# Next-layer weight loads and modulation tasks moved into the last MoE expert, with most layer-1 modulation computed on TensorE

A Trainium2 kernel in Tile, reviewed for correctness before it was run.

## The reference

~~~python
import jax, jax.numpy as jnp
from jax import lax
import numpy as np
D_MODEL = 1024
BATCH = 1
SEQ = 256
DEPTH = 2
HEAD_DIM = 64
D_MIX = D_MODEL
RET_HEADS = 4
GMLP_GROUPS = 4
NSA_HEADS = 8
NSA_KV_HEADS = 2
NSA_GROUP = NSA_HEADS // NSA_KV_HEADS
RET_WIDTH = RET_HEADS * HEAD_DIM
GMLP_WIDTH = GMLP_GROUPS * HEAD_DIM
NSA_WIDTH = NSA_HEADS * HEAD_DIM
KV_WIDTH = NSA_KV_HEADS * HEAD_DIM
N_BRANCH = 3
RET_CHUNK = 128
GMLP_CHUNK = 128
CMP_LEN = 32
CMP_STRIDE = 16
CMP_HIDDEN = 128
SEL_BLOCK = 64
SEL_TOPK = 8
WINDOW = 512
NSA_Q_BLOCK = 64
ROPE_THETA = 10000.0
N_EXPERTS = 16
N_EXPERT_GROUPS = 4
EXPERTS_PER_GROUP = N_EXPERTS // N_EXPERT_GROUPS
EXPERT_TOPK = 2
D_EXPERT = 512
NORM_EPS = 1e-6
NEG_INF = -1e30
FORCE_SCORE = 1e4
IN_SPLITS = (RET_WIDTH, RET_WIDTH, RET_WIDTH, RET_WIDTH, GMLP_WIDTH, GMLP_WIDTH, NSA_WIDTH,
             KV_WIDTH, KV_WIDTH, KV_WIDTH, KV_WIDTH, KV_WIDTH, KV_WIDTH, NSA_HEADS * N_BRANCH)
N_IN = sum(IN_SPLITS)
kernel_name = "hybrid_retention_gmlp_nsa_grouped_moe"
def rms_norm(x, g):
    xf = x.astype(jnp.float32)
    y = xf * lax.rsqrt(jnp.mean(xf * xf, axis=-1, keepdims=True) + NORM_EPS)
    return (y * g.astype(jnp.float32)).astype(x.dtype)
def layer_norm(x, g):
    xf = x.astype(jnp.float32)
    mu = jnp.mean(xf, axis=-1, keepdims=True)
    var = jnp.mean(jnp.square(xf - mu), axis=-1, keepdims=True)
    return ((xf - mu) * lax.rsqrt(var + NORM_EPS) * g.astype(jnp.float32)).astype(x.dtype)
def rope(x, pos):
    half = x.shape[-1] // 2
    inv_freq = jnp.power(ROPE_THETA, -jnp.arange(half, dtype=jnp.float32) / half)
    ang = pos.astype(jnp.float32)[..., None] * inv_freq
    cos = jnp.cos(ang)[:, :, None, :]
    sin = jnp.sin(ang)[:, :, None, :]
    xf = x.astype(jnp.float32)
    x1, x2 = xf[..., :half], xf[..., half:]
    return jnp.concatenate([x1 * cos - x2 * sin, x1 * sin + x2 * cos], axis=-1).astype(x.dtype)
def retention(q, k, v, g, pos, norm_g):
    B, S, H, d = q.shape
    C = RET_CHUNK
    nC = S // C
    dt = q.dtype
    q = rope(q, pos)
    k = rope(k, pos) * (d ** -0.5)
    log_gamma = jnp.log1p(-jnp.power(2.0, -5.0 - jnp.arange(H, dtype=jnp.float32)))
    idx = jnp.arange(C, dtype=jnp.float32)
    diff = idx[:, None] - idx[None, :]
    decay_in = jnp.where(diff >= 0, jnp.exp(jnp.maximum(diff, 0.0)[None] * log_gamma[:, None, None]), 0.0).astype(dt)
    decay_q = jnp.exp((idx + 1.0)[:, None] * log_gamma[None]).astype(dt)
    decay_k = jnp.exp((C - 1.0 - idx)[:, None] * log_gamma[None]).astype(dt)
    decay_chunk = jnp.exp(C * log_gamma).astype(dt)
    qc = q.reshape(B, nC, C, H, d).swapaxes(0, 1)
    kc = k.reshape(B, nC, C, H, d).swapaxes(0, 1)
    vc = v.reshape(B, nC, C, H, d).swapaxes(0, 1)
    def step(state, qkv):
        qb, kb, vb = qkv
        inner = jnp.einsum('bnhd,bmhd->bhnm', qb, kb) * decay_in
        o = jnp.einsum('bhnm,bmhe->bnhe', inner, vb)
        o = o + jnp.einsum('bnhd,bhde->bnhe', qb, state) * decay_q[None, :, :, None]
        state = state * decay_chunk[None, :, None, None] + jnp.einsum('bmhd,bmhe->bhde', kb * decay_k[None, :, :, None], vb)
        return state, o
    state0 = jnp.zeros((B, H, d, d), dt)
    _, o = lax.scan(step, state0, (qc, kc, vc))
    o = rms_norm(o.swapaxes(0, 1).reshape(B, S, H, d), norm_g)
    return o.reshape(B, S, H * d) * jax.nn.silu(g)
def chunked_spatial_gating(u, v, ln_g, w_s, b_s):
    B, S, _ = u.shape
    nC = S // GMLP_CHUNK
    u = jax.nn.gelu(u)
    v = layer_norm(jax.nn.gelu(v), ln_g)
    vc = v.reshape(B, nC, GMLP_CHUNK, GMLP_GROUPS, HEAD_DIM)
    causal = jnp.tril(jnp.ones((GMLP_CHUNK, GMLP_CHUNK), dtype=bool))
    w = jnp.where(causal[None], w_s, 0.0)
    s = jnp.einsum('gts,bnsgc->bntgc', w, vc) + b_s.T[None, None, :, :, None]
    return u * s.reshape(B, S, GMLP_WIDTH)
def compress_blocks(kv, pe, w1, w2):
    B, S, G, d = kv.shape
    chunks = kv.reshape(B, S // CMP_STRIDE, CMP_STRIDE, G, d)
    blocks = jnp.concatenate([chunks[:, :-1], chunks[:, 1:]], axis=2)
    h = jax.nn.gelu(jnp.einsum('bnlgd,ldh->bngh', blocks + pe[None, None, :, None, :], w1))
    return jnp.einsum('bngh,hd->bngd', h, w2)
def masked_softmax(s, mask):
    p = jax.nn.softmax(jnp.where(mask, s.astype(jnp.float32), NEG_INF), axis=-1)
    return p * mask
def native_sparse_attention(q, kc_raw, vc_raw, ks, vs, kw, vw, gate_logits, pos,
                            q_norm_g, k_norm_g, pe_k, pe_v, w1_k, w2_k, w1_v, w2_v):
    B, S, H, d = q.shape
    G, R = NSA_KV_HEADS, NSA_GROUP
    dt = q.dtype
    scale = d ** -0.5
    q = rope(rms_norm(q, q_norm_g), pos)
    kc = compress_blocks(kc_raw, pe_k, w1_k, w2_k)
    vc = compress_blocks(vc_raw, pe_v, w1_v, w2_v)
    kc = rope(rms_norm(kc, k_norm_g[0]), pos[:, CMP_LEN - 1::CMP_STRIDE])
    ks = rope(rms_norm(ks, k_norm_g[1]), pos)
    kw = rope(rms_norm(kw, k_norm_g[2]), pos)
    n_cmp = kc.shape[1]
    n_sel = S // SEL_BLOCK
    top_n = min(SEL_TOPK, n_sel)
    cmp_start = jnp.arange(n_cmp) * CMP_STRIDE
    cmp_end = cmp_start + CMP_LEN - 1
    sel_start = jnp.arange(n_sel) * SEL_BLOCK
    overlap = ((cmp_start[:, None] < sel_start[None] + SEL_BLOCK) & (cmp_start[:, None] + CMP_LEN > sel_start[None])).astype(jnp.float32)
    ks_blk = ks.reshape(B, n_sel, SEL_BLOCK, G, d).transpose(0, 3, 1, 2, 4)
    vs_blk = vs.reshape(B, n_sel, SEL_BLOCK, G, d).transpose(0, 3, 1, 2, 4)
    kw_pad = jnp.pad(kw, ((0, 0), (WINDOW, 0), (0, 0), (0, 0)))
    vw_pad = jnp.pad(vw, ((0, 0), (WINDOW, 0), (0, 0), (0, 0)))
    gates = jax.nn.sigmoid(gate_logits.reshape(B, S, G, R, N_BRANCH))
    n_blk = S // NSA_Q_BLOCK
    q_blocks = q.reshape(B, n_blk, NSA_Q_BLOCK, G, R, d).swapaxes(0, 1)
    g_blocks = gates.reshape(B, n_blk, NSA_Q_BLOCK, G, R, N_BRANCH).swapaxes(0, 1)
    b_ix = jnp.arange(B)[:, None, None, None]
    g_ix = jnp.arange(G)[None, :, None, None]
    sel_off = jnp.arange(SEL_BLOCK)
    win_off = jnp.arange(NSA_Q_BLOCK + WINDOW) - WINDOW
    j = jnp.arange(n_sel)
    def block(args):
        i, qb, gb = args
        t = i * NSA_Q_BLOCK + jnp.arange(NSA_Q_BLOCK)
        s_c = jnp.einsum('bqgrd,bngd->bgrqn', qb, kc) * scale
        p_c = masked_softmax(s_c, cmp_end[None, :] <= t[:, None])
        o_c = jnp.einsum('bgrqn,bngd->bqgrd', p_c.astype(dt), vc)
        imp = jnp.einsum('bgrqn,nj->bgqj', p_c, overlap)
        cur = t // SEL_BLOCK
        forced = (j[None] == 0) | (j[None] == cur[:, None]) | (j[None] == cur[:, None] - 1)
        allowed = sel_start[None] <= t[:, None]
        score = jnp.where(forced, FORCE_SCORE, jnp.where(allowed, imp, -1.0))
        _, idx = lax.top_k(score, top_n)
        k_g = ks_blk[b_ix, g_ix, idx]
        v_g = vs_blk[b_ix, g_ix, idx]
        tok = idx[..., None] * SEL_BLOCK + sel_off
        m_s = (tok <= t[None, None, :, None, None]).reshape(B, G, 1, NSA_Q_BLOCK, top_n * SEL_BLOCK)
        s_s = jnp.einsum('bqgrd,bgqkld->bgrqkl', qb, k_g).reshape(B, G, R, NSA_Q_BLOCK, top_n * SEL_BLOCK) * scale
        p_s = masked_softmax(s_s, m_s).reshape(B, G, R, NSA_Q_BLOCK, top_n, SEL_BLOCK)
        o_s = jnp.einsum('bgrqkl,bgqkld->bqgrd', p_s.astype(dt), v_g)
        start = i * NSA_Q_BLOCK
        k_w = lax.dynamic_slice_in_dim(kw_pad, start, NSA_Q_BLOCK + WINDOW, axis=1)
        v_w = lax.dynamic_slice_in_dim(vw_pad, start, NSA_Q_BLOCK + WINDOW, axis=1)
        spos = start + win_off
        m_w = (spos[None] <= t[:, None]) & (t[:, None] - spos[None] < WINDOW) & (spos[None] >= 0)
        s_w = jnp.einsum('bqgrd,bsgd->bgrqs', qb, k_w) * scale
        p_w = masked_softmax(s_w, m_w)
        o_w = jnp.einsum('bgrqs,bsgd->bqgrd', p_w.astype(dt), v_w)
        return gb[..., 0:1] * o_c + gb[..., 1:2] * o_s + gb[..., 2:3] * o_w
    out = lax.map(block, (jnp.arange(n_blk), q_blocks, g_blocks))
    return out.swapaxes(0, 1).reshape(B, S, H * d)
def grouped_moe(h, router_w, router_b, w_gate, w_up, w_down):
    B, S, D = h.shape
    probs = jax.nn.softmax((h @ router_w).astype(jnp.float32), axis=-1)
    sel = (probs + router_b.astype(jnp.float32)).reshape(B, S, N_EXPERT_GROUPS, EXPERTS_PER_GROUP)
    group_score = jnp.sum(lax.top_k(sel, EXPERT_TOPK)[0], axis=-1)
    best_group = jnp.argmax(group_score, axis=-1)
    in_group = (best_group[..., None] == jnp.arange(N_EXPERT_GROUPS))[..., None]
    sel = jnp.where(in_group, sel, NEG_INF).reshape(B, S, N_EXPERTS)
    _, top_idx = lax.top_k(sel, EXPERT_TOPK)
    top_w = jnp.take_along_axis(probs, top_idx, axis=-1)
    top_w = top_w / jnp.sum(top_w, axis=-1, keepdims=True)
    gates = jnp.einsum('bske,bsk->bse', jax.nn.one_hot(top_idx, N_EXPERTS, dtype=jnp.float32), top_w).astype(h.dtype)
    out = jnp.zeros_like(h)
    for e in range(N_EXPERTS):
        a = jax.nn.silu(h @ w_gate[e]) * (h @ w_up[e])
        out = out + (gates[..., e:e + 1] * a) @ w_down[e]
    return out
def setup_inputs(seed: int = 0) -> dict:
    key = jax.random.key(seed)
    ks = jax.random.split(key, 32)
    f32 = jnp.float32
    nrm = lambda k, shape, s: jax.random.normal(k, shape, f32) * s
    L = DEPTH
    return {
        "x": nrm(ks[0], (BATCH, SEQ, D_MODEL), 1.0),
        "c": nrm(ks[1], (BATCH, D_MODEL), 1.0),
        "positions": (jnp.arange(SEQ, dtype=jnp.int32)[None, :] + jax.random.randint(ks[2], (BATCH, 1), 0, 1024, dtype=jnp.int32)),
        "ada_w": nrm(ks[3], (L, D_MODEL, 6 * D_MODEL), 0.5 * D_MODEL ** -0.5),
        "ada_b": nrm(ks[4], (L, 6 * D_MODEL), 0.02),
        "norm_mix_g": 1.0 + nrm(ks[5], (L, D_MODEL), 0.05),
        "norm_ffn_g": 1.0 + nrm(ks[6], (L, D_MODEL), 0.05),
        "w_in": nrm(ks[7], (L, D_MODEL, N_IN), D_MODEL ** -0.5),
        "w_out": nrm(ks[8], (L, D_MIX, D_MODEL), D_MIX ** -0.5),
        "ret_norm_g": 1.0 + nrm(ks[9], (L, RET_HEADS, HEAD_DIM), 0.05),
        "gmlp_ln_g": 1.0 + nrm(ks[10], (L, GMLP_WIDTH), 0.05),
        "gmlp_ws": nrm(ks[11], (L, GMLP_GROUPS, GMLP_CHUNK, GMLP_CHUNK), GMLP_CHUNK ** -0.5),
        "gmlp_b": 1.0 + nrm(ks[12], (L, GMLP_GROUPS, GMLP_CHUNK), 0.05),
        "nsa_q_norm_g": 1.0 + nrm(ks[13], (L, HEAD_DIM), 0.05),
        "nsa_k_norm_g": 1.0 + nrm(ks[14], (L, N_BRANCH, HEAD_DIM), 0.05),
        "cmp_pe_k": nrm(ks[15], (L, CMP_LEN, HEAD_DIM), 0.1),
        "cmp_pe_v": nrm(ks[16], (L, CMP_LEN, HEAD_DIM), 0.1),
        "cmp_w1_k": nrm(ks[17], (L, CMP_LEN, HEAD_DIM, CMP_HIDDEN), (CMP_LEN * HEAD_DIM) ** -0.5),
        "cmp_w2_k": nrm(ks[18], (L, CMP_HIDDEN, HEAD_DIM), CMP_HIDDEN ** -0.5),
        "cmp_w1_v": nrm(ks[19], (L, CMP_LEN, HEAD_DIM, CMP_HIDDEN), (CMP_LEN * HEAD_DIM) ** -0.5),
        "cmp_w2_v": nrm(ks[20], (L, CMP_HIDDEN, HEAD_DIM), CMP_HIDDEN ** -0.5),
        "router_w": nrm(ks[21], (D_MODEL, N_EXPERTS), D_MODEL ** -0.5),
        "router_b": nrm(ks[22], (N_EXPERTS,), 0.01),
        "moe_w_gate": nrm(ks[23], (L, N_EXPERTS, D_MODEL, D_EXPERT), D_MODEL ** -0.5),
        "moe_w_up": nrm(ks[24], (L, N_EXPERTS, D_MODEL, D_EXPERT), D_MODEL ** -0.5),
        "moe_w_down": nrm(ks[25], (L, N_EXPERTS, D_EXPERT, D_MODEL), D_EXPERT ** -0.5),
    }
def reference(x, c, positions, ada_w, ada_b, norm_mix_g, norm_ffn_g, w_in, w_out,
              ret_norm_g, gmlp_ln_g, gmlp_ws, gmlp_b, nsa_q_norm_g, nsa_k_norm_g,
              cmp_pe_k, cmp_pe_v, cmp_w1_k, cmp_w2_k, cmp_w1_v, cmp_w2_v,
              router_w, router_b, moe_w_gate, moe_w_up, moe_w_down):
    B, S, _ = x.shape
    offsets = [int(o) for o in np.cumsum(IN_SPLITS)[:-1]]
    for l in range(DEPTH):
        mod = jax.nn.silu(c) @ ada_w[l] + ada_b[l]
        sh1, sc1, g1, sh2, sc2, g2 = [m[:, None, :] for m in jnp.split(mod, 6, axis=-1)]
        h = rms_norm(x, norm_mix_g[l]) * (1.0 + sc1) + sh1
        z = h @ w_in[l]
        rq, rk, rv, rg, gu, gv, nq, kc, vc, kse, vse, kwi, vwi, gl = jnp.split(z, offsets, axis=-1)
        head = lambda a, n: a.reshape(B, S, n, HEAD_DIM)
        y_ret = retention(head(rq, RET_HEADS), head(rk, RET_HEADS), head(rv, RET_HEADS), rg, positions, ret_norm_g[l])
        y_gmlp = chunked_spatial_gating(gu, gv, gmlp_ln_g[l], gmlp_ws[l], gmlp_b[l])
        y_nsa = native_sparse_attention(
            head(nq, NSA_HEADS), head(kc, NSA_KV_HEADS), head(vc, NSA_KV_HEADS),
            head(kse, NSA_KV_HEADS), head(vse, NSA_KV_HEADS), head(kwi, NSA_KV_HEADS), head(vwi, NSA_KV_HEADS),
            gl, positions, nsa_q_norm_g[l], nsa_k_norm_g[l],
            cmp_pe_k[l], cmp_pe_v[l], cmp_w1_k[l], cmp_w2_k[l], cmp_w1_v[l], cmp_w2_v[l])
        y = jnp.concatenate([y_ret, y_gmlp, y_nsa], axis=-1) @ w_out[l]
        x = x + g1 * y
        h2 = rms_norm(x, norm_ffn_g[l]) * (1.0 + sc2) + sh2
        x = x + g2 * grouped_moe(h2, router_w, router_b, moe_w_gate[l], moe_w_up[l], moe_w_down[l])
    return x
_drawn_inputs = setup_inputs
def setup_inputs(seed=0):
    import zlib
    import numpy as np
    out = dict(_drawn_inputs(seed))
    spreads = {}
    factors = {'gmlp_ln_g': 2.721,
     'nsa_q_norm_g': 3.568,
     'nsa_k_norm_g': 8.0,
     'cmp_pe_k': 3.745,
     'ret_norm_g': 3.321,
     'cmp_pe_v': 2.71,
     'gmlp_b': 3.292}
    for name, (base, spread) in spreads.items():
        noise = np.random.default_rng([zlib.crc32(name.encode()), seed]).standard_normal(out[name].shape)
        drawn = base * np.exp(spread * noise) if base else spread * noise
        out[name] = __import__('jax').numpy.asarray(drawn.astype(out[name].dtype))
    for name, factor in factors.items():
        out[name] = (out[name] * factor).astype(out[name].dtype)
    return out
~~~

## The kernel before

This version passed the check below.

Parts that the change does not touch are left out, as marked.

~~~python
import contextlib
import numpy as np
import concourse.bass as bass
import concourse.tile as tile
from concourse import mybir
from concourse.masks import make_identity
F32 = mybir.dt.float32
F32R = mybir.dt.float32r
BF16 = mybir.dt.bfloat16
I32 = mybir.dt.int32
AF = mybir.ActivationFunctionType
OP = mybir.AluOpType
AX = mybir.AxisListType
PSUM = bass.MemoryType.PSUM
L = 2
S = 256
NE = 16
CAP = 64
RING = 11
RES = 13
ND = 4
CAB = (((0, 2, 15), (0, 0, 16)), ((2, 4, 4), (0, 2, 8), (2, 4, 15), (0, 0, 16)))
TB = 1
PEV = ((3,), ())
LK = 2
F1 = True
F2 = False
ENG4 = (mybir.EngineType.PE, mybir.EngineType.Activation, mybir.EngineType.DVE, mybir.EngineType.SP)
NOVF = 7
OVE = 8
CAB0 = (0, 0)
OFL = LFL = True
GROUPS = (1, 0, 2, 3)
EORD = (0, 1, 2, 3)
WARM = (1, 6)
WV = (0, 1, 5)
NPA = ("0011", "0011")
S4P = ("00000000", "01111111")
WP = (3, 3)
TASKV = ((2, 3, 4, 5), (2, 3, 4, 5))
XRA = ((1, 1), (1, 0))
XSV = ((1, 1), (1, 0))
ADB = "D"
LAG = (0, 0, 1, 3)
FIRST = "a0 00 a1 10 a2 20 a3 a4 01 a5 11 a6 21 a7"
RETJ = (0, 1)
EPS = 1e-6
OVF = True
NEG = -1e30
GK = 2.0 * float(np.sqrt(2.0 / np.pi))
TWO_PI = 2.0 * float(np.pi)
C1 = 6.28125
C2 = 0.0019350051879882812
C3 = TWO_PI - C1 - C2
ORDER = ["s3 cmp s5 a01.0 a01.1 a01.2 a01.3 s4 a02.0 a02.1 o1 o0 a02.2 a02.3 a10.0 a10.1 a10.2 a10.3".split(),
         "s0 s1 s2 cmp s3 a11.0 a11.1 s5 a11.2 a11.3 s4 a12.0 a12.1 o1 o0 a12.2 a12.3".split()]
FILL = [["00000000", "00000000", "10101010", "10100000", "00", "21212121", "2222000000000000", 0],
        ["01010101", "01010101", "00000000", "00101010", "00", "10101010", "2222000000000000", 0, "000000000000000000000000"]]
SM = {}
_o = 0
for _n, _w in (("adab", 48), ("gmix", 8), ("gffn", 8), ("pe", 32), ("retg", 2), ("lng", 2),
               ("qkg", 4), ("w2", 128), ("cT", 8)):
    SM[_n] = (_o, _w)
    _o += _w
SMW = _o
def trunk(tc, I, out):
    nc = tc.nc
    P = 128
    V, A, G, T, Y = nc.vector, nc.scalar, nc.gpsimd, nc.tensor, nc.sync
    import contextlib
    ctx = contextlib.ExitStack()
    with ctx:
        cp = ctx.enter_context(tc.tile_pool(name="cp", bufs=1))
        ring = ctx.enter_context(tc.tile_pool(name="ring", bufs=RING))
        ps = ctx.enter_context(tc.tile_pool(name="ps", bufs=8, space=PSUM))
        up = ctx.enter_context(tc.tile_pool(name="up", bufs=1))
        NB = {"b8": 2, "c6": 2, "f4": 3, "t2": 7, "k1": 7, "wh": 5}
        def tl(cls, shape, name, dt=F32):
            return up.tile([P] + shape, dt, tag=cls, name=name, bufs=NB[cls])
        def sml(shape, name, dt=F32, bufs=1):
            return up.tile([P] + shape, dt, tag="s_" + name, name=name, bufs=bufs)
        def bank(tag="W", name="pw"):
            return ps.tile([P, 512], F32, tag=tag if ND else "b", name=name, bufs=(ND if tag == "D" else 8 - ND))
        def slot(src, name="slot"):
            n = src.shape[-1]
            t = ring.tile([P, 2048], F32, tag="slot", name=name)
            Y.dma_start(t[:, :n], src)
            return t
        def slots(src, name="slot"):
            n = src.shape[-1] // 2
            return [slot(src[:, n * i:n * i + n], name) for i in range(2)]
        sm = [cp.tile([P, SMW], F32, name=f"sm{l}") for l in range(L)]
        xT = cp.tile([P, 8, S], F32, name="xT")
# ... lines 94 to 96 left out
        ident = cp.tile([P, P], F32, name="ident")
        make_identity(nc, ident)
        epsc = cp.tile([P, 3], F32, name="epsc")
        G.memset(epsc[:, 0:1], EPS)
        G.memset(epsc[:, 1:2], 64.0 * EPS)
        G.memset(epsc[:, 2:3], 1.0)
        onesd = cp.tile([P, P], F32, name="onesd")
        G.memset(onesd, 1.0 / 1024)
        def sigm(out, x, scale=-1.0):
            A.activation(out, x, AF.Exp, scale=scale)
            A.activation(out, out, AF.Ln, bias=epsc[:, 2:3])
            A.activation(out, out, AF.Exp, scale=-1.0)
        def gelu(out, x, shape):
# ... lines 110 to 122 left out
        fr = cp.tile([P, 2], F32, name="fr")
# ... lines 124 to 126 left out
        sb_ = cp.tile([P, 1024], F32, name="sb_")
        sigm(sb_, cb_)
        V.tensor_tensor(sb_, sb_, cb_, op=OP.mult)
        sT = cp.tile([P, 8], F32, name="sT")
        scol = cp.tile([P, 8, 32], F32, name="scol")
        sel2 = cp.tile([P, 2], F32, name="sel2")
# ... lines 133 to 137 left out
        cosT = cp.tile([P, S], F32, name="cosT")
        sinT = cp.tile([P, S], F32, name="sinT")
        ang = tl("k1", [S], "ang")
        V.tensor_copy(ang, pi)
        V.tensor_scalar(ang, ang, fr[:, 0:1], None, op0=OP.mult)
        kf = tl("k1", [S], "kf")
        V.tensor_scalar(kf, ang, 1.0 / TWO_PI, 12582912.0, op0=OP.mult, op1=OP.add)
        V.tensor_scalar(kf, kf, -12582912.0, None, op0=OP.add)
        for cst in (C1, C2, C3):
            V.scalar_tensor_tensor(ang, kf, -cst, ang, op0=OP.mult, op1=OP.add)
        V.tensor_scalar(ang, ang, 3.1415925, -3.1415925, op0=OP.min, op1=OP.max)
        def angles(after):
            with tc.issue_after(after):
                A.activation(sinT, ang, AF.Sin, scale=fr[:, 1:2])
                sin_ = A.activation(cosT, ang, AF.Sin, scale=0.5)
            V.tensor_tensor(cosT, cosT, cosT, op=OP.mult)
            V.tensor_scalar(cosT, cosT, -2.0, 1.0, op0=OP.mult, op1=OP.add)
            with tc.issue_after(sin_.ins):
                return exp_ln_tables()
        mods = [cp.tile([P, 48], F32, name=f"mod{l}") for l in range(L)]
        def load_ada(l, q, s):
            return slots(I["adaw"][l, q, s], "adaslot")
        def ada_half(l, q, k, w):
            d = slice(16 * q + 2 * k, 16 * q + 2 * k + 2)
            mv_, ab_ = mods[l][:, d], smv(l, "adab")[:, d]
            for b in range(2):
                wb = w[:, 1024 * b:1024 * b + 1024]
                V.scalar_tensor_tensor(wb, wb, 1.0, sb_, op0=OP.mult, op1=OP.mult, accum_out=mv_[:, b:b + 1])
            V.tensor_tensor(mv_, mv_, ab_, op=OP.add)
        def ada_tasks(l, v, ws):
            ws = [w for p_ in ws for w in p_]
            if v not in PEV[l]:
                return [lambda k=k: ada_half(l, v // 2, 4 * (v % 2) + k, ws[k]) for k in range(4)]
            st = []
            tag = "W" if v in WV else "D"
            def step(k):
                if k == 0:
                    st.append(bank(tag, "pad"))
                for kk in range(2):
                    for hf in range(2):
                        j = 32 * (2 * kk + hf)
                        T.matmul(st[0][j:j + 32, :], scol[:, 2 * k + kk, :], ws[k][:, 1024 * kk + 512 * hf:1024 * kk + 512 * hf + 512],
                                 start=k == 0, stop=k == 3, skip_group_check=True)
                if k == 3:
                    pc = tl("t2", [512], "pc")
                    A.copy(pc, st[0])
                    pt = bank(tag, "pad2")
                    for i in range(4):
                        T.matmul(pt[:, 2 * i:2 * i + 2], pc[:, P * i:P * i + P], sel2, start=True, stop=True)
                    V.tensor_tensor(mod(l, v).rearrange("p (h i) -> p h i", h=2), pt[:, :8].rearrange("p (i h) -> p h i", h=2),
                                    smv(l, "adab")[:, 8 * v:8 * v + 8].rearrange("p (h i) -> p h i", h=2), op=OP.add)
            return [lambda k=k: step(k) for k in range(4)]
        def mod(l, v):
            return mods[l][:, v:16:2] if l == 0 and v < 2 else mods[l][:, 8 * v:8 * v + 8]
        def load_s(l, i):
            return slots(I["win4"][l] if i == 5 else I["win"][l, i], "winslot")
        def half(src, i):
            n = src.shape[-1] // 2
            return [slot(src[:, n * i:n * i + n])]
        a00, ld0 = [], {}
        for w in FIRST.split():
            if w[0] == "a":
                a00 += half(I["adaw"][0, 0, int(w[1]) // 2], int(w[1]) % 2)
            else:
                ld0.setdefault("s" + w[0], []).extend(half(I["win"][0, int(w[0])], int(w[1])))
        bo = cp.tile([P, 2, P], F32, name="bo")
        G.memset(bo, 0.0)
# ... lines 205 to 207 left out
        perm = cp.tile([P, P], F32, name="perm")
# ... lines 209 to 212 left out
        dup = cp.tile([P, 2, P], F32, name="dup")
# ... lines 214 to 216 left out
        identb = cp.tile([P, P], BF16, name="identb")
        V.tensor_copy(identb, ident)
        tri = tl("t2", [2, P], "tri")
        G.memset(tri, 0.0)
        G.affine_select(out=tri, in_=tri, compare_op=OP.is_ge, fill=NEG, base=0,
                        pattern=[[0, 2], [-1, P]], channel_multiplier=1)
        trib = cp.tile([P, 2, P], BF16, name="trib")
        V.tensor_copy(trib, tri)
        ub = cp.tile([P, P], BF16, name="ub")
        G.memset(ub, 0.0)
        G.affine_select(out=ub, in_=ub, compare_op=OP.is_ge, fill=1.0, base=0,
                        pattern=[[-1, P]], channel_multiplier=1)
        oneb = cp.tile([P, P], BF16, name="oneb")
        G.memset(oneb, 1.0)
        zb = cp.tile([P, P], BF16, name="zb")
        G.memset(zb, 0.0)
        cm01 = cp.tile([P, 2, 16], F32, name="cm01")
        G.memset(cm01, 1.0)
        G.affine_select(out=cm01, in_=cm01, compare_op=OP.is_ge, fill=0.0, base=-31,
                        pattern=[[128, 2], [-16, 16]], channel_multiplier=1)
        cmneg = cp.tile([P, 2, 16], F32, name="cmneg")
        G.memset(cmneg, 0.0)
        G.affine_select(out=cmneg, in_=cmneg, compare_op=OP.is_ge, fill=NEG, base=-31,
                        pattern=[[128, 2], [-16, 16]], channel_multiplier=1)
        hm = cp.tile([P, 4, 2], F32, name="hm")
        G.memset(hm, 1.0)
        G.affine_select(out=hm, in_=hm, compare_op=OP.is_ge, fill=0.0, base=0,
                        pattern=[[-16, 4], [-64, 2]], channel_multiplier=1)
        G.affine_select(out=hm, in_=hm, compare_op=OP.is_ge, fill=0.0, base=15,
                        pattern=[[16, 4], [64, 2]], channel_multiplier=-1)
        iot = cp.tile([P, 2, CAP], F32, name="iot")
        G.iota(iot, pattern=[[0, 2], [1, CAP]], base=1, channel_multiplier=0, allow_small_or_imprecise_dtypes=True)
        csel = cp.tile([P, 2, 2, 16], F32, name="csel")
# ... lines 250 to 256 left out
        kcr = cp.tile([P, 2, 16], F32, name="kcr")
        G.memset(kcr, 0.0)
        W4 = cp.tile([P, 8, 16], F32, name="W4")
        G.memset(W4, 0.0)
        cu = cp.tile([P, 2, 24], F32, name="cu")
        G.memset(cu, 0.0)
        dec = cp.tile([P, 4, 256], F32, name="dec")
        rw = cp.tile([P, 8, 16], F32, name="rw")
        rb = cp.tile([P, 16], F32, name="rb")
        sel4 = cp.tile([P, 16], F32, name="sel4")
# ... lines 267 to 269 left out
        def tables(after):
            with tc.issue_after(after):
                exp_ln_tables()
        def rms_r(l, src, last=None):
            pm = bank("W", "pm")
            for c in range(8):
                sq = tl("k1", [S], "sq")
                sq_ = A.activation(sq, src[:, c, :], AF.Square)
                T.matmul(pm[:, :S], onesd, sq, start=c == 0, stop=c == 7)
            if last is not None:
                last(sq_.ins)
            r = tl("k1", [S], "r")
            A.activation(r, pm[:, :S], AF.Ln, bias=epsc[:, 0:1])
            A.activation(r, r, AF.Exp, scale=-0.5)
            return r
        def rms(l, gname, vs, vc, src):
# ... lines 286 to 293 left out
            return h
        wc, fl = [0], [0]
        def whl(wv, n):
            hl = tl("wh", [2, 512], "whl", F32R)
            hi, lo = hl[:, 0, :n], hl[:, 1, :n]
            with contextlib.ExitStack() as st:
                for i_ in fence[1:]:
                    st.enter_context(tc.issue_after(i_))
                A.copy(hi, wv)
                wc[0] += 1
                (G if wc[0] % WP[fl[0]] == 0 else V).tensor_tensor(lo, wv, hi.bitcast(F32), op=OP.subtract)
            return hi, lo
        def mm3(o, a, b, start, stop):
            T.matmul(o, a[0], b[0], start=start, stop=False, skip_group_check=True)
            T.matmul(o, a[0], b[1], start=False, stop=False, skip_group_check=True)
            T.matmul(o, a[1], b[0], start=False, stop=stop, skip_group_check=True)
        def rope_norm(pool, xs, sq, n, nt, gcol, pg, cos, sin, outs, sumidx, eps):
            pr = bank("W", "pr")
            prv = pr[:, :n * nt].rearrange("p (t n) -> p t n", t=nt)
            T.matmul(pr[:, :n * nt], pg, xs, start=True, stop=True)
            pm = bank("W", "pm2")
            pmv = pm[:, :n * nt].rearrange("p (t n) -> p t n", t=nt)
            T.matmul(pm[:, :n * nt], bo[:, sumidx, :], sq, start=True, stop=True)
            r = tl("t2", [nt, n], "rnr")
            A.activation(r, pmv, AF.Ln, bias=eps)
            A.activation(r, r, AF.Exp, scale=-0.5)
            a = tl("t2", [nt, n], "rna")
            b = tl("t2", [nt, n], "rnb")
            cb = cos.unsqueeze(1).to_broadcast([P, nt, n])
            sb = sin.unsqueeze(1).to_broadcast([P, nt, n])
            V.scalar_tensor_tensor(a, xs, gcol, cb, op0=OP.mult, op1=OP.mult)
            V.tensor_tensor(b, prv, sb, op=OP.mult)
            V.tensor_tensor(a, a, b, op=OP.add)
            V.tensor_tensor(outs, a, r, op=OP.mult)
        fence = []
        for l in range(L):
            yy_ = []
            with contextlib.nullcontext():
                for nm in ("yhi", "ylo"):
                    t = ring.tile([P, 8, S], F32R, tag="slot", name=nm)
                    V.tensor_copy(t[:, 0, 0:1], epsc[:, 0:1])
                    yy_.append(t)
            yhi, ylo = yy_
            ld = dict(ld0) if l == 0 else {}
            fl[0] = l
            for n in ORDER[l]:
                if n[0] == "s":
                    ld[n] = load_s(l, int(n[1]))
                elif n == "cmp":
                    ld[n] = slots(I["cmpw"][l], "cmpslot")
                elif n[0] == "o":
                    ld[n] = slots(I["wout"][l, int(n[1])], "woslot")
                else:
                    ld[n] = load_ada(int(n[1]), int(n[2]), int(n[4]))
            tasks = []
            for v in TASKV[l]:
                tasks += ada_tasks(l, v, [ld[f"a{l}{v // 2}.{2 * (v % 2) + i}"] for i in range(2)])
            if l == 0:
                for v in (0, 1):
                    tasks += ada_tasks(1, v, [ld[f"a10.{2 * v + i}"] for i in range(2)])
            def fill(n):
                for _ in range(int(n)):
                    if tasks:
                        tasks.pop(0)()
            if True:
                pp = up
                r = rms_r(l, xT, angles if l == 0 else tables)
                hhi = tl("b8", [8, S], "hhi", F32R)
                hlo = tl("b8", [8, S], "hlo", F32R)
                gs = sml([8], "gs", bufs=2)
                if l:
                    V.scalar_tensor_tensor(gs, mod(l, 1), 1.0, smv(l, "gmix"), op0=OP.add, op1=OP.mult)
                def hchunk(c):
                    if l == 0:
                        ada_half(0, 0, c, a00[c])
                        V.scalar_tensor_tensor(gs[:, c:c + 1], mods[l][:, 2 * c + 1:2 * c + 2], 1.0, smv(l, "gmix")[:, c:c + 1],
                                               op0=OP.add, op1=OP.mult)
                    sh = mod(l, 0)[:, c:c + 1]
                    t = tl("k1", [S], "ht")
                    V.scalar_tensor_tensor(t, xT[:, c, :], gs[:, c:c + 1], r, op0=OP.mult, op1=OP.mult)
                    A.activation(hhi[:, c, :], t, AF.Identity, bias=sh)
                    V.scalar_tensor_tensor(hlo[:, c, :], t, sh, hhi[:, c, :].bitcast(F32), op0=OP.add, op1=OP.subtract)
                if l:
                    for c in range(8):
                        hchunk(c)
                def put(k0, n, src):
                    A.copy(yhi[:, k0:k0 + n, :], src)
                    V.tensor_tensor(ylo[:, k0:k0 + n, :], src, yhi[:, k0:k0 + n, :].bitcast(F32), op=OP.subtract)
                qkg = smv(l, "qkg")
                pgs = []
                for i in range(4):
                    t = sml([P], "pg", bufs=3)
                    V.tensor_scalar(t, perm, qkg[:, i:i + 1], None, op0=OP.mult)
                    pgs.append(t)
                wsT = tl("t2", [4, P], "wsT")
                bsv = sml([2, P], "bsv")
                def small_loads(after):
                    with tc.issue_after(after):
                        A.dma_start(wsT, I["ws"][l].rearrange("p (g t) -> p g t", g=4))
                        A.dma_start(bsv, I["bs"][l].rearrange("p (t n) -> p t n", t=2))
# ... lines 394 to 398 left out
                    G.affine_select(out=wsT, in_=wsT, compare_op=OP.is_ge,
                                    fill=0.0, base=0, pattern=[[0, 4], [1, P]], channel_multiplier=-1)
                def dz(idx, dst_fn, tag="D"):
                    pz = [bank(tag, "pz") for _ in range(2)]
                    def step(c):
                        w = whl(ld[f"s{idx}"][c // 4][:, 512 * (c % 4):512 * (c % 4) + 512], 512)
                        for t in range(4):
                            d = slice(P * t, P * t + P)
                            mm3(pz[t // 2][:, S * (t % 2):S * (t % 2) + S], (w[0][:, d], w[1][:, d]),
                                (hhi[:, c, :], hlo[:, c, :]), c == 0 and t % 2 == 0, c == 7)
                        if c == 7:
                            for t in range(2):
                                dst_fn(2 * t, pz[t].rearrange("p (u n) -> p u n", u=2))
                    return step
                def tm(idx, n, dst_fn, tag="D"):
                    pz = [bank(tag, "pz") for _ in range(2)]
                    def step(c):
                        w = whl(ld[f"s{idx}"][c // 4][:, n * (c % 4):n * (c % 4) + n], n)
                        for tt in range(2):
                            d = slice(P * tt, P * tt + P)
# ... lines 419 to 429 left out
                sqk = tl("t2", [2, S], "sqk")
                def s0(t, pz):
                    if t == 0:
                        small_loads(A.copy(zkc, pz).ins)
                    else:
                        A.copy(zk, pz)
                        A.activation(sqk, pz, AF.Square)
                qn = tl("f4", [4, S], "qn")
                def s1(t, pz):
                    zq = tl("t2", [2, S], "zq")
                    sqq = tl("t2", [2, S], "sqq")
                    A.copy(zq, pz)
                    A.activation(sqq, pz, AF.Square)
                    rope_norm(pp, zq, sqq, S, 2, qkg[:, 0:1], pgs[0], cosT, sinT, qn[:, t:t + 2, :], 1, epsc[:, 1:2])
                vt = tl("f4", [2, 512], "vt")
                def s2(tag):
                    return tm(2, 512, lambda tt, pz: A.copy(vt[:, tt, :], pz), tag)
                if l:
                    run(dz(0, s0), lambda c: fill(FILL[l][8][c]))
                else:
                    steps = [hchunk, dz(0, s0)] + [dz(1, s1)][:LK] + [s2("W")][:LK - 1]
                    for c in range(8 + LAG[-1]):
                        for step, lag in zip(steps, LAG):
# ... lines 453 to 455 left out
                for b in range(2):
                    rope_norm(pp, zk[:, b:b + 1, :], sqk[:, b:b + 1, :], S, 1, qkg[:, 2 + b:3 + b], pgs[2 + b],
                              cosT, sinT, kr[:, b:b + 1, :], 0, epsc[:, 0:1])
                E = tl("f4", [2, 16, 2, 16], "E")
                pe = smv(l, "pe").rearrange("p (v i) -> p v i", v=2)
                for kv in range(2):
# ... lines 462 to 465 left out
                    for hh in range(2):
                        rows = slice(64 * hh, 64 * hh + 64)
                        src = pd[rows, :].rearrange("p (g n i e) -> p i e g n", g=2, n=16, e=2)[:, :, hh]
                        for w in range(2):
                            cp_ = A.copy if w else V.tensor_copy
                            cp_(E[rows, kv, 8 * w:8 * w + 8, :, 0:15], src[:, :, :, w:w + 15])
                def comp():
                    ph = bank("W", "ph")
                    for m in range(8):
                        for j in range(4):
                            kv, par = divmod(j, 2)
                            i = 2 * m + par
                            T.matmul(ph[32 * j:32 * j + 32, :P], E[:, kv, i].rearrange("p g n -> p (g n)"),
                                     ld["cmp"][kv][:, P * i:P * i + P], start=m == 0, stop=m == 7, skip_group_check=True)
                    raw = tl("k1", [P], "raw")
                    A.copy(raw, ph[:, :P])
# ... lines 482 to 511 left out
                rr = tl("f4", [4, S], "rr")
                def s3(t, pz):
                    zr = tl("t2", [2, S], "zr")
                    A.copy(zr, pz)
# ... lines 516 to 526 left out
                gat = sml([2, 24], "gat")
                def s5(tt, pz):
                    sigm(gat[:, tt, :], pz[:, 256:280])
                    gelu(gv[:, tt, :], pz[:, :256], [256])
# ... lines 531 to 619 left out
                def retention(t):
# ... lines 621 to 642 left out
                    V.scalar_tensor_tensor(yr[:, t, :], po[:, :S], smv(l, "retg")[:, t:t + 1], sq, op0=OP.mult, op1=OP.mult)
                def s4(t, pz):
                    if t == 0:
                        e = tl("t2", [2, S], "sge")
# ... lines 647 to 760 left out
def moe(tc, nc, l, env):
# ... lines 762 to 764 left out
    P = 128
    V, A, G, T, Y = nc.vector, nc.scalar, nc.gpsimd, nc.tensor, nc.sync
# ... lines 767 to 779 left out
    if True:
# ... lines 781 to 795 left out
        def tokens():
            for q in range(2):
                for tt in range(2):
# ... lines 799 to 804 left out
                    else:
                        late.append(lambda tt=tt, d=d, xs=xs: V.tensor_tensor(lo[:, tt, d], xs, hi[:, tt, d].bitcast(F32), op=OP.subtract))
        def sm_(shape, nm, dt=F32):
            return sml(shape, nm, dt)
        plv = lg
# ... lines 810 to 820 left out
        for tt in range(2):
            V.scalar_tensor_tensor(sel[:, tt, :], pr[:, tt, :], su[:, tt:tt + 1], rb, op0=OP.mult, op1=OP.add)
        def wins(x, Wt, nm):
            n = x.shape[1]
            for d in range(1, 4):
# ... lines 826 to 918 left out
        lastu = [None]
        def up(xg, xs, w1, gu=None, cs=range(8)):
            gu = gu or bank("W", "pgu")
            for c in cs:
# ... lines 923 to 926 left out
        def act(gu):
# ... lines 928 to 930 left out
            return a
        def turn(a):
            pa = bank("W", "paT")
            for ib in range(2):
# ... lines 935 to 937 left out
            return aT
        def down(aT, wd, pT, gc, flat=False):
            py = bank("W", "py")
            for fc in range(4):
# ... lines 942 to 945 left out
            if flat:
                yy = [tl("f4", [512], f"yy{i}", F32R) for i in range(2)]
                last[0] = A.activation(yy[0], py, AF.Copy, scale=gc).ins
                V.scalar_tensor_tensor(yy[1], py, gc, yy[0].bitcast(F32), op0=OP.mult, op1=OP.subtract)
                return yy
            yy = []
            for hf in range(2):
                r_ = slice(64 * hf, 64 * hf + 64)
                y = tl("f4", [512], f"yy{hf}", F32R)
                ya = A.activation(y[0:64, :], py[r_, :], AF.Copy, scale=gc[r_, :])
                V.scalar_tensor_tensor(y[64:128, :], py[r_, :], gc[r_, :], y[0:64, :].bitcast(F32), op0=OP.mult,
                                       op1=OP.subtract)
                yy.append(y)
                last[0] = ya.ins
            return yy
        def combine(yy, pT, flat=False):
            for u in range(4) if flat else ():
                for i in range(2):
                    for hf in range(2):
                        db, r_ = 4 * hf + u, slice(64 * hf, 64 * hf + 64)
                        T.matmul(mo[db // 2][:, S * (db % 2):S * (db % 2) + S], yy[i][r_, P * u:P * u + P], pT[r_, :],
                                 start=False, stop=False, skip_group_check=True)
            if flat:
                return
            for db in range(8):
                T.matmul(mo[db // 2][:, S * (db % 2):S * (db % 2) + S], yy[db // 4][:, P * (db % 4):P * (db % 4) + P], pT,
                         start=False, stop=False, skip_group_check=True)
        def extras():
            cu = g_["cu"]
            V.tensor_scalar(cu[:, 0, 8:24], nf, -1.0, 0.0, op0=OP.add, op1=OP.max)
            for i, d in enumerate((1, 2, 4, 8)):
# ... lines 977 to 989 left out
        def overflow(eid, ei, cs):
            n = nc.values_load(ei[0:1, NOVF:NOVF + 1], engines=ENG4, min_val=0, max_val=NOVF)
            keep = []
            def load(r):
                er = nc.values_load(ei[0:1, r:r + 1], engines=(mybir.EngineType.SP,), min_val=0, max_val=NE - 1)
                if not keep:
                    keep.append([g_["ring"].tile([P, 2048], F32, tag="slot", name="w1ovf") for _ in range(4)])
                    keep.append([tl_("wh", [1024], "wdo") for _ in range(2)] + [tl_("c6", [2, 1024], "wdo2")])
                src = I["w1"][l][bass.ds(er, 1)]
                for i in range(4):
# ... lines 1000 to 1005 left out
                wb = keep[1][:2] + [keep[1][2][:, 0], keep[1][2][:, 1]]
                return (lambda c, j: wa[c // 2][:, c % 2, j, :]), (lambda fc: wb[fc])
            def round_(r):
                with tc.If(n > r):
                    if r == 0:
                        reuse.append({})
                    w1, wd = load(r)
                    oh = sml([16], "st")
# ... lines 1014 to 1019 left out
                    for tt in range(2):
                        V.scalar_tensor_tensor(sc, rks[:, tt, :], 1.0, oh, op0=OP.mult, op1=OP.mult, accum_out=r2[:, tt:tt + 1])
                        V.scalar_tensor_tensor(sc, gate[:, tt, :], 1.0, oh, op0=OP.mult, op1=OP.mult, accum_out=gs_[:, tt:tt + 1])
                    V.tensor_scalar(r2, r2, -float(r * CAP), None, op0=OP.add)
                    Pd = one_hot(r2)
                    Pr = tl("k1", [2, 2 * CAP], "Pr", F32R)
                    V.tensor_copy(Pr, Pd)
                    xo = gather_few(Pr)
                    gu = up(lambda c: xo[:, c, :], 0, w1)
                    pT, gc = scatter_tables(Pd, gs_.unsqueeze(2), 0)
                    combine(down(turn(act(gu)), wd, pT, gc, OFL), pT, OFL)
                    if r < NOVF - 1:
                        round_(r + 1)
                    if r == 0:
                        reuse.pop()
            round_(0)
        def group(e4):
            Pm = tl("t2", [2, 4 * CAP], "Pm", F32R)
            for tt in range(2):
                V.tensor_tensor(Pm[:, tt, :].rearrange("p (e s) -> p e s", e=4),
                                iot[:, 0:1, :].to_broadcast([P, 4, CAP]),
                                rk[:, tt, 4 * GROUPS[e4]:4 * GROUPS[e4] + 4].unsqueeze(2).to_broadcast([P, 4, CAP]), op=OP.is_equal)
            xg = []
            while late:
                late.pop(0)()
            def piece(c0, u):
                if u == 0:
                    xg.append(tl("t2", [2, 4 * CAP], "xg"))
                return xg[c0 // 2], u
            gather(Pm, 4 * CAP, piece)
            return lambda c: xg[c // 2][:, c % 2, :]
        last = [None, None, None]
        xgs = {0: group(0)}
        pend = None
        for e in range(NE):
            e4, ee = divmod(e, 4)
            eo = EORD[ee]
            er = 4 * GROUPS[e4] + eo
            wa = [t.rearrange("p (c j n) -> p c j n", c=2, j=2) for i in range(2) for t in slots(I["w1"][l, er, i], "w1slot")]
            wb = []
            for i in range(2):
                wb.append(tl("wh", [1024], "wd_"))
                Y.dma_start(wb[i], I["wd"][l, er][:, 1024 * i:1024 * i + 1024])
            w2_ = tl("c6", [2, 1024], "wd2")
            Y.dma_start(w2_, I["wd"][l, er][:, 2048:4096].rearrange("p (f n) -> p f n", f=2))
            wb += [w2_[:, 0], w2_[:, 1]]
            w1 = lambda c, j, wa=wa: wa[c // 2][:, c % 2, j, :]
            wd = lambda fc, wb=wb: wb[fc]
            CA, CB = next(x[:2] for x in CAB[l] if e < x[2]) if ee else CAB0
            gu = up(xgs[e4], CAP * eo, w1, None, range(CA)) if CA else None
            if TB == 0:
                pT, gc = scatter_tables(one_hot(rk[:, :, er]), gate, er)
            if pend:
                aT = turn(pend[0])
            gu = up(xgs[e4], CAP * eo, w1, gu, range(CA, CB))
            if pend:
                combine(down(aT, *pend[1:]), pend[2])
            if TB == 1:
                pT, gc = scatter_tables(one_hot(rk[:, :, er]), gate, er)
            gu = up(xgs[e4], CAP * eo, w1, gu, range(CB, 8))
            if TB == 2:
                pT, gc = scatter_tables(one_hot(rk[:, :, er]), gate, er)
            pend = (act(gu), wd, pT, gc)
            with fence_(rk_, F2):
                g_["fill"](FILL[l][6][e])
            if ee == 3 and e4 < 3:
                xgs[e4 + 1] = group(e4 + 1)
            if e == 0:
                ovf = extras()
            if e == OVE:
                overflow(*ovf)
            if e == RES:
                last[2] = lastu[0]
        combine(down(turn(pend[0]), *pend[1:], LFL), pend[2], LFL)
        for m in (0, 4, 1, 5, 2, 6, 3, 7) if LFL else range(8):
            b, u = m // 2, m % 2
            last[1] = V.scalar_tensor_tensor(xT[:, m, :], mo[b][:, S * u:S * u + S], mod(l, 5)[:, m:m + 1], xT[:, m, :],
                                   op0=OP.mult, op1=OP.add).ins
        return [last[2]] + last[:2]
def pack(inp):
    f = {k: np.asarray(v) for k, v in inp.items()}
    L = 2
    C = np.ascontiguousarray
    o = {}
    o["xT"] = C(f["x"][0].T.reshape(8, 128, 256).transpose(1, 0, 2))
    o["c"] = C(f["c"].reshape(1, 1024))
    o["pos"] = C(f["positions"].reshape(1, 256))
    fr = np.power(np.float32(10000.0), -np.arange(32, dtype=np.float32) / np.float32(32)).astype(np.float32)
    sg = np.concatenate([-np.ones(32, np.float32), np.ones(32, np.float32)])
    o["freq"] = C(np.stack([np.tile(fr, 4), np.tile(sg, 2)], 1))
    lg = np.log1p(-np.power(2.0, -5.0 - np.arange(4)))
    m = np.arange(128)[:, None]
    n = np.arange(256)[None]
    dec = np.stack([np.where(n >= m, np.exp((n - m) * g), 0.0) for g in lg], 1)
    o["decay"] = C((dec / 8).astype(np.float32))
    blk = [8 * v + i for i in range(8) for v in range(2)] + list(range(16, 48))
    aw = f["ada_w"].transpose(0, 2, 1).reshape(L, 48, 128, 1024)
    aw = np.stack([aw[0, blk], aw[1]])
    aw = C(aw.reshape(L, 3, 4, 4, 128, 1024).transpose(0, 1, 2, 4, 3, 5)).reshape(L, 6, 2, 128, 4096)
    nat = f["ada_w"].reshape(L, 2, 4, 128, 6, 1024).transpose(0, 4, 1, 3, 2, 5).reshape(L, 6, 2, 128, 4096)
    for l in range(L):
        for v in PEV[l]:
            aw[l, v] = nat[l, v]
    o["adaw"] = aw.reshape(L, 3, 4, 128, 4096)
    w = f["w_in"].reshape(L, 8, 128, 2840)
    cols = lambda a, b: list(range(a, b))
    q = []
    for j in range(4):
# ... lines 1128 to 1138 left out
    pe = np.stack([f["cmp_pe_k"], f["cmp_pe_v"]], 1).reshape(L, 2, 16, 128).transpose(0, 3, 1, 2).reshape(L, 128, 32)
    t2 = lambda a: a.reshape(L, 2, 128).transpose(0, 2, 1)
    qk = np.concatenate([f["nsa_q_norm_g"][:, None], f["nsa_k_norm_g"]], 1)
    qk = np.concatenate([qk, qk], 2).transpose(0, 2, 1)
    w2 = np.stack([f["cmp_w2_k"], f["cmp_w2_v"]], 2).reshape(L, 128, 128)
    bs = np.repeat(f["gmlp_b"].reshape(L, 2, 2, 1, 128), 64, 3).reshape(L, 2, 128, 128).transpose(0, 2, 1, 3).reshape(L, 128, 256)
    ws = f["gmlp_ws"].transpose(0, 3, 1, 2).reshape(L, 128, 512)
    col = lambda a: a.reshape(L, -1, 128).transpose(0, 2, 1)
    o["sm"] = C(np.concatenate([np.stack([col(f["ada_b"])[0][:, blk], col(f["ada_b"])[1]]), col(f["norm_mix_g"]), col(f["norm_ffn_g"]), pe,
                                t2(f["ret_norm_g"]), t2(f["gmlp_ln_g"]), qk, w2,
# ... lines 1149 to 1151 left out
    o["rw"] = C(f["router_w"].reshape(8, 128, 16).transpose(1, 0, 2))
    o["rb"] = C(np.repeat(f["router_b"][None], 128, 0))
    gu = np.stack([f["moe_w_gate"].reshape(L, 16, 8, 128, 2, 256), f["moe_w_up"].reshape(L, 16, 8, 128, 2, 256)], 5)
    o["w1"] = C(gu.reshape(L, 16, 2, 4, 128, 2, 2, 256).transpose(0, 1, 2, 4, 3, 5, 6, 7)).reshape(L, 16, 2, 128, 4096)
    o["wd"] = C(f["moe_w_down"].reshape(L, 16, 4, 128, 1024).transpose(0, 1, 3, 2, 4)).reshape(L, 16, 128, 4096)
    return o
def kernel(**inputs):
# ... lines 1159 to 1162 left out
    I = {n[:-5]: nc.dram_tensor(n, a.shape, mybir.dt.from_np(a.dtype), kind="ExternalInput").ap() for n, a in arrays.items()}
    out = nc.dram_tensor("out_dram", (128, 8, S), F32, kind="ExternalOutput").ap()
    with tile.TileContext(nc) as tc:
        trunk(tc, I, out)
    r = run_bass_kernel_spmd(nc, [arrays], core_ids=[0])
# ... lines 1168 to 1170 left out
~~~

## The change

The change removes the bubble between layer 0's MoE and layer 1. Layer 1's ring loads are issued at the last expert of layer 0, and a task list shared by both layers lets modulation steps run between the final `turn`, `down`, `combine` and the next norm. Five of layer 1's six modulation vectors move from VectorE to TensorE matmuls, using the tile layout that layer 0 already uses for one vector. The fill schedule, warm-up counts and PSUM tags are retuned to match.

~~~diff
--- before.py
+++ after.py
@@ -20,9 +20,9 @@
 RES = 13
 ND = 4
 CAB = (((0, 2, 15), (0, 0, 16)), ((2, 4, 4), (0, 2, 8), (2, 4, 15), (0, 0, 16)))
 TB = 1
-PEV = ((3,), ())
+PEV = ((3,), (0, 1, 2, 3, 5))
 LK = 2
 F1 = True
 F2 = False
 ENG4 = (mybir.EngineType.PE, mybir.EngineType.Activation, mybir.EngineType.DVE, mybir.EngineType.SP)
@@ -31,10 +31,10 @@
 CAB0 = (0, 0)
 OFL = LFL = True
 GROUPS = (1, 0, 2, 3)
 EORD = (0, 1, 2, 3)
-WARM = (1, 6)
-WV = (0, 1, 5)
+WARM = (1, 1)
+WV = ((0, 1, 5), (0, 1, 2, 3, 5))
 NPA = ("0011", "0011")
 S4P = ("00000000", "01111111")
 WP = (3, 3)
 TASKV = ((2, 3, 4, 5), (2, 3, 4, 5))
@@ -52,11 +52,12 @@
 C1 = 6.28125
 C2 = 0.0019350051879882812
 C3 = TWO_PI - C1 - C2
 ORDER = ["s3 cmp s5 a01.0 a01.1 a01.2 a01.3 s4 a02.0 a02.1 o1 o0 a02.2 a02.3 a10.0 a10.1 a10.2 a10.3".split(),
-         "s0 s1 s2 cmp s3 a11.0 a11.1 s5 a11.2 a11.3 s4 a12.0 a12.1 o1 o0 a12.2 a12.3".split()]
-FILL = [["00000000", "00000000", "10101010", "10100000", "00", "21212121", "2222000000000000", 0],
-        ["01010101", "01010101", "00000000", "00101010", "00", "10101010", "2222000000000000", 0, "000000000000000000000000"]]
+         "s0 a11.0 a11.1 a11.2 a11.3 s1 s2 cmp s3 s5 yy s4 a12.0 a12.1 o1 o0 a12.2 a12.3".split()]
+FILL = [["00000000", "00000000", "10101010", "10000000", "00", "21212020", "0000000000000000", 8],
+        ["00000000", "00000000", "00000000", "00000000", "00", "10101010", "0000000000000000", 4, "000000000000000000000000"]]
+TAIL = (1, 2, 2, 3)
 SM = {}
 _o = 0
 for _n, _w in (("adab", 48), ("gmix", 8), ("gffn", 8), ("pe", 32), ("retg", 2), ("lng", 2),
                ("qkg", 4), ("w2", 128), ("cT", 8)):
@@ -168,9 +169,9 @@
             ws = [w for p_ in ws for w in p_]
             if v not in PEV[l]:
                 return [lambda k=k: ada_half(l, v // 2, 4 * (v % 2) + k, ws[k]) for k in range(4)]
             st = []
-            tag = "W" if v in WV else "D"
+            tag = "W" if v in WV[l] else "D"
             def step(k):
                 if k == 0:
                     st.append(bank(tag, "pad"))
                 for kk in range(2):
@@ -325,40 +326,49 @@
             V.tensor_tensor(b, prv, sb, op=OP.mult)
             V.tensor_tensor(a, a, b, op=OP.add)
             V.tensor_tensor(outs, a, r, op=OP.mult)
         fence = []
-        for l in range(L):
-            yy_ = []
-            with contextlib.nullcontext():
-                for nm in ("yhi", "ylo"):
-                    t = ring.tile([P, 8, S], F32R, tag="slot", name=nm)
-                    V.tensor_copy(t[:, 0, 0:1], epsc[:, 0:1])
-                    yy_.append(t)
-            yhi, ylo = yy_
-            ld = dict(ld0) if l == 0 else {}
-            fl[0] = l
+        tasks, lds, yys = [], [dict(ld0), {}], [None, None]
+        def fill(n):
+            for _ in range(int(n)):
+                if tasks:
+                    tasks.pop(0)()
+        def y_tiles(l):
+            yys[l] = []
+            for nm in ("yhi", "ylo"):
+                t = ring.tile([P, 8, S], F32R, tag="slot", name=nm)
+                V.tensor_copy(t[:, 0, 0:1], epsc[:, 0:1])
+                yys[l].append(t)
+        def loads(l):
+            ld = lds[l]
             for n in ORDER[l]:
                 if n[0] == "s":
                     ld[n] = load_s(l, int(n[1]))
                 elif n == "cmp":
                     ld[n] = slots(I["cmpw"][l], "cmpslot")
+                elif n == "yy":
+                    y_tiles(l)
                 elif n[0] == "o":
                     ld[n] = slots(I["wout"][l, int(n[1])], "woslot")
                 else:
                     ld[n] = load_ada(int(n[1]), int(n[2]), int(n[4]))
-            tasks = []
             for v in TASKV[l]:
-                tasks += ada_tasks(l, v, [ld[f"a{l}{v // 2}.{2 * (v % 2) + i}"] for i in range(2)])
+                tasks.extend(ada_tasks(l, v, [ld[f"a{l}{v // 2}.{2 * (v % 2) + i}"] for i in range(2)]))
             if l == 0:
                 for v in (0, 1):
-                    tasks += ada_tasks(1, v, [ld[f"a10.{2 * v + i}"] for i in range(2)])
-            def fill(n):
-                for _ in range(int(n)):
-                    if tasks:
-                        tasks.pop(0)()
+                    tasks.extend(ada_tasks(1, v, [ld[f"a10.{2 * v + i}"] for i in range(2)]))
+        for l in range(L):
+            if l == 0:
+                y_tiles(0)
+                loads(0)
+            yhi, ylo = yys[l] or (None, None)
+            ld = lds[l]
+            fl[0] = l
             if True:
                 pp = up
                 r = rms_r(l, xT, angles if l == 0 else tables)
+                if l:
+                    fill(TAIL[3])
                 hhi = tl("b8", [8, S], "hhi", F32R)
                 hlo = tl("b8", [8, S], "hlo", F32R)
                 gs = sml([8], "gs", bufs=2)
                 if l:
@@ -1062,8 +1072,10 @@
                 Y.dma_start(wb[i], I["wd"][l, er][:, 1024 * i:1024 * i + 1024])
             w2_ = tl("c6", [2, 1024], "wd2")
             Y.dma_start(w2_, I["wd"][l, er][:, 2048:4096].rearrange("p (f n) -> p f n", f=2))
             wb += [w2_[:, 0], w2_[:, 1]]
+            if e == NE - 1 and l + 1 < L:
+                g_["loads"](l + 1)
             w1 = lambda c, j, wa=wa: wa[c // 2][:, c % 2, j, :]
             wd = lambda fc, wb=wb: wb[fc]
             CA, CB = next(x[:2] for x in CAB[l] if e < x[2]) if ee else CAB0
             gu = up(xgs[e4], CAP * eo, w1, None, range(CA)) if CA else None
@@ -1089,9 +1101,15 @@
             if e == OVE:
                 overflow(*ovf)
             if e == RES:
                 last[2] = lastu[0]
-        combine(down(turn(pend[0]), *pend[1:], LFL), pend[2], LFL)
+        tail = [g_["fill"] if l + 1 < L else lambda n: None][0]
+        aT = turn(pend[0])
+        tail(TAIL[0])
+        yy = down(aT, *pend[1:], LFL)
+        tail(TAIL[1])
+        combine(yy, pend[2], LFL)
+        tail(TAIL[2])
         for m in (0, 4, 1, 5, 2, 6, 3, 7) if LFL else range(8):
             b, u = m // 2, m % 2
             last[1] = V.scalar_tensor_tensor(xT[:, m, :], mo[b][:, S * u:S * u + S], mod(l, 5)[:, m:m + 1], xT[:, m, :],
                                    op0=OP.mult, op1=OP.add).ins
~~~

## The check

The check is the build for the chip, then a run in the instruction-level simulator with its race detector on. The run must end, and the outputs must be finite and agree with the reference within bounds. The ways it can end:

A. it passes
B. a data race: two accesses to the same memory (SBUF, PSUM or DRAM) that nothing orders, a PSUM bank conflict among them
C. a semaphore race: a wait that different increments can meet, or an increment or clear that is not ordered with a wait and can change what the wait sees
D. deadlock or hang: instructions wait on each other for ever, whether the build finds the cycle, the simulator stops, or the run times out
E. NaN or inf turns up in an output or on the way
F. wrong values: finite, but they differ from the reference by more than the check allows
G. a read of memory that was never written or still holds another tile's data, or an access out of bounds
H. the build refuses the kernel: no space, an operand or instruction that the hardware rules do not allow, or a check of the builder such as low-precision accumulation
I. the chip stops the program with an error

## The review, before the run

**Task count (least trusted).** `tasks` is now one list for both layers, and the slack of "2222" in `FILL[l][6]` is gone.
- 40 tasks are queued: 16 for layer 0, 8 for layer 1's v0 and v1, and 16 from `loads(1)`.
- Layer 0's strings give 4 + 1 + 10 = 15, and entry 7 gives 8.
- `TAIL` gives 1 + 2 + 2 + 3 = 8. Layer 1 gives 4 in entry 5 and 4 in entry 7.
- If every character is used exactly once, the sum is 39. The missing task would be v5's `k == 3` step, which writes `mod(1, 5)`. Those columns would stay NaN.
- With one more fill in layer 0, everything lines up. Then 16 + 8 finish before the tail, and the tail does v2 and v3. Entry 5 does v4, the only vector left on VectorE, and entry 7 does v5.
- Leaving v4 out of `PEV[1]` fits only that alignment. Removing exactly three fills from a nominal 18 also suggests that the effective count was 19. The use sites of entries 2 to 5 and 7 are not shown, so this stays open.

**Ring (11 slots).** In code, `loads(l + 1)` follows expert 15's four `w1slot` tiles, so no layer-0 ring load queues behind it.
- s0 and the four a11 items take 10 slots. They need only the w1 tiles of experts 13 to 15 to drain.
- Each TensorE step k reads one slot, so a11 frees slot by slot. s1, s2, cmp, s3 and s5 follow.
- `yy` is first written after s5, by a VectorE copy that may wait for a slot. Layer 0 already does this: 14 first loads exceed 11 slots ahead of its y tiles.
- Later, y 2 + s4 2 + v4 4 + o 4 = 12. The last waits for the first slot that s4 or v4 frees, and neither depends on `wout`. No cycle found.

**PSUM.** `WV[1]` puts all layer-1 TensorE vectors on tag W, with four banks. `mo` and v3 of layer 0 are on D.
- When aligned, the tail opens paT, v2's pad, py, pad2, v3's pad, then `pm`. At most about three are live together, and none waits on a later one.
- v3 closes in `fill(TAIL[3])`, before layer 1's projections.
- Within a pad bank the four (kk, hf) matmuls go to `j = 32 * (2 * kk + hf)`, one quadrant each. The PSUM page of the Trainium skill says the start clear works per bank and quadrant, so the `start=k == 0` flags do not clear each other.

**Layouts.** `pack` copies `nat[l, v]` for every v in `PEV`. Layer 1's `adab` and `mod(1, v)` are in natural order; only layer 0's v < 2 is interleaved. The slot for step k holds row chunks 2k and 2k+1, matching `scol[:, 2 * k + kk, :]`. The a10 keys map v0 to .0 and .1, and v1 to .2 and .3. v4 still goes through `ada_half` into columns 32 to 39.

**Python wiring.** `yys[1]` is set by `loads(1)` inside layer 0's `moe`, before layer 1 unpacks it. "yy" is tested before the `load_ada` branch. `g_["loads"]` needs an entry in `env`. `g_["fill"]`, `g_["ring"]` and `g_["cu"]` suggest that it holds the caller's locals. If not, the build stops with a KeyError.

**Ordering.** All tiles go through Tile, which tracks the accesses to `mods`, `pc`, ring tiles and banks. The `fence[1:]` edges hold layer-1 weight splits behind the last `down` activation and the residual update. Neither of those depends on a layer-1 split.

**Other tiles.** `pc` needs one of seven t2 buffers. At the tail, four hold group 3's xg, so there is room.

**Numerics.** The fp32 TensorE path already computes layer 0's v3, which feeds the router, and passed. Extending it to more vectors adds only rounding.

Chances: A 62%, B 1%, C 1%, D 9%, E 13%, F 4%, G 6%, H 3%, I 1%.

Forecast: A.

## The result

The version read memory that it had not written, or went out of bounds.

~~~text
RuntimeError: Attempt to read data for sbuf tensor mod1_118 (id: 24) accessed memory that's partially uninitialized
~~~

## The repair

A later version passed the same check. Against the failing version:

~~~diff
--- before.py
+++ after.py
@@ -48,19 +48,19 @@
 OVF = True
 NEG = -1e30
 GK = 2.0 * float(np.sqrt(2.0 / np.pi))
 TWO_PI = 2.0 * float(np.pi)
 C1 = 6.28125
 C2 = 0.0019350051879882812
 C3 = TWO_PI - C1 - C2
 ORDER = ["s3 cmp s5 a01.0 a01.1 a01.2 a01.3 s4 a02.0 a02.1 o1 o0 a02.2 a02.3 a10.0 a10.1 a10.2 a10.3".split(),
          "s0 a11.0 a11.1 a11.2 a11.3 s1 s2 cmp s3 s5 yy s4 a12.0 a12.1 o1 o0 a12.2 a12.3".split()]
-FILL = [["00000000", "00000000", "10101010", "10000000", "00", "21212020", "0000000000000000", 8],
+FILL = [["00000000", "00000000", "10101010", "10100000", "00", "21212020", "0000000000000000", 8],
         ["00000000", "00000000", "00000000", "00000000", "00", "10101010", "0000000000000000", 4, "000000000000000000000000"]]
 TAIL = (1, 2, 2, 3)
 SM = {}
 _o = 0
 for _n, _w in (("adab", 48), ("gmix", 8), ("gffn", 8), ("pe", 32), ("retg", 2), ("lng", 2),
                ("qkg", 4), ("w2", 128), ("cT", 8)):
     SM[_n] = (_o, _w)
     _o += _w
 SMW = _o
~~~

## Why

**The fault.** `fill` pops tasks from one shared list and stops quietly when the list is empty (`if tasks:`). Nothing checks the opposite case, tasks left over at the end. The `FILL` and `TAIL` tables now hold one fill too few.

Tasks queued, four per vector:
- Layer 0: `TASKV[0]` gives 16, and layer 1's v0 and v1 give 8.
- `loads(1)`: `TASKV[1]` gives 16.
- Total: 40.

Fills, one use per character:
- Layer 0: `"10101010"` 4, `"10000000"` 1, `"21212020"` 10, entry 7 is 8. Sum 23.
- `TAIL`: 1 + 2 + 2 + 3 = 8.
- Layer 1: `"10101010"` 4, entry 7 is 4. Sum 8.
- Total: 39.

Most `fill` call sites are left out. The one for entry 6, `g_["fill"](FILL[l][6][e])`, takes one character per trip, and so does entry 8's.

**How the shortage travels.** Assume the tables are used in the order layer 0, tail, layer 1.
- Layer 0 runs 23 of its 24 tasks, so the tail begins with the last step of layer 1's v1.
- The tail then does all of v2 and three steps of v3.
- Entry 5 does v3's last step and three steps of v4.
- Entry 7 does v4's last step and v5's first three.
- v5's fourth step never runs.

For v5, on the TensorE path, only `k == 3` writes `mod(l, v)`. Columns 40 to 47 of `mods[1]` are therefore never written at all. The closing residual reads them as `mod(l, 5)[:, m:m + 1]`. The tile's name comes from `name=f"mod{l}"`, so `mod1_118` is this tensor.

**Why the version before passed.** Its strings sum to 26 fills for 24 tasks in layer 0 and to 23 for 16 in layer 1. The `"2222000000000000"` entries drained any remainder during the first experts. The change set both to zeros and left no slack.

**The repair.** One character changes: `FILL[0][3]` goes back from `"10000000"` to `"10100000"`. Layer 0 then has 24 fills, and the total is 24 + 8 + 8 = 40. Each group lines up: layer 0 and v0, v1 before the tail, v2 and v3 in the tail, v4 in entry 5, v5 in entry 7. This is a cure, since the missing step now runs and writes its columns. It restores no slack.

The ring order, `PEV`, `WV`, `WARM` and the tail wiring are the same in the passing version, so none of them is the fault.

**Not settled.** The message names the tensor, not the instruction. If entry 7 is consumed after layer 1's second norm, a read of `mod(1, 4)` would come first, with columns 38 and 39 still unwritten. Either read has the same cause.

## On a chip

Yes, it would do harm: layer 1's last gate vector is never computed, so the final residual would scale the MoE output by whatever those SBUF bytes held, with no wait or ordering to object. This rests on the code; no chip run is shown.

## The review in hindsight

The review found the cause and forecast A. It counted 40 tasks against 39 fills and named the missing step: "The missing task would be v5's `k == 3` step, which writes `mod(1, 5)`."

It then argued the deficit away: "With one more fill in layer 0, everything lines up", and "Removing exactly three fills from a nominal 18 also suggests that the effective count was 19". A schedule that would fit with one more fill is just what an off-by-one looks like. It is no evidence of an uncounted fill.

The shown code spoke against 19: the use sites of entries 6 and 8 take one character per trip. Layer 0 has 16 tasks of its own, and 18 minus 2 reaches that as well as 19 minus 3 does, so the cut of three may simply have been one too many. The old version's pass could not support 19 either, since its sums of 26 and 23 cover 24 and 16 tasks without any extra fill.

The remaining use sites are left out above, so certainty was not available. Even so, the plain count deserved more weight than an alignment that needed an unseen fill. The review gave E 13% and G 6%. The checker stopped at the read itself, which is G.

## What to carry to other kernels

When work is spread over a kernel by count tables, add up the work items and the slots after every retuning. Check that slots are at least as many as items, and that each item runs before its result is read. A drain that guards only against an empty list hides the shortage, and once the surplus entries are removed, a shortfall in the count can leave a buffer unwritten. If the plain count is short by one, treat it as the fault until a line of code supplies the missing one.
